# A change to a kernel

A Trainium2 kernel in Tile for eight cores. Each change is traced through the code before it is run; then its result is given, and at the end why.

## The inputs

From the reference program:

~~~python
D_MODEL = 1024
BATCH = 1
SEQ = 512
DEPTH = 2
HEAD_DIM = 64
N_HEADS_A = D_MODEL // HEAD_DIM // 2
N_GROUPS_B = D_MODEL // HEAD_DIM // 2
WIDTH_A = N_HEADS_A * HEAD_DIM
WIDTH_B = N_GROUPS_B * HEAD_DIM
MIX_WIDTH = WIDTH_A + WIDTH_B
MIX_IN_WIDTH = 3 * WIDTH_A + 2 * WIDTH_B
DILATED_PATTERNS = ((128, 1), (512, 4), (2048, 16))
SGU_CHUNK = 128
RWKV_HEADS = D_MODEL // HEAD_DIM
D_DECAY_LORA = 64
D_AAA_LORA = 64
D_MV_LORA = 32
D_GATE_LORA = 160
RWKV_GN_EPS = 64e-5
N_EXPERTS = 16
N_EXPERT_GROUPS = 4
EXPERTS_PER_GROUP = N_EXPERTS // N_EXPERT_GROUPS
TOP_K = 2
D_EXPERT = 256
N_EVEN = (DEPTH + 1) // 2
N_ODD = DEPTH // 2
RMS_EPS = 1e-6
kernel_name = 'hybrid_dilated_sgu_rwkv7_grouped_moe'
~~~

The reference program's inputs, by name, type and shape, before any split over the cores:

~~~text
x: bfloat16 [1, 512, 1024]
c: bfloat16 [1, 1024]
ada_w: bfloat16 [2, 2, 1024, 3072]
ada_b: bfloat16 [2, 2, 3072]
mix_w_in: bfloat16 [1, 1024, 2560]
mix_w_out: bfloat16 [1, 1024, 1024]
sgu_norm_g: bfloat16 [1, 512]
sgu_w: bfloat16 [1, 8, 128, 128]
sgu_b: bfloat16 [1, 8, 128]
rwkv_mu: bfloat16 [1, 6, 1024]
rwkv_w_rkv: bfloat16 [1, 3, 1024, 1024]
rwkv_w_o: bfloat16 [1, 1024, 1024]
rwkv_w0: bfloat16 [1, 1024]
rwkv_w1: bfloat16 [1, 1024, 64]
rwkv_w2: bfloat16 [1, 64, 1024]
rwkv_a0: bfloat16 [1, 1024]
rwkv_a1: bfloat16 [1, 1024, 64]
rwkv_a2: bfloat16 [1, 64, 1024]
rwkv_v0: bfloat16 [0, 1024]
rwkv_v1: bfloat16 [0, 1024, 32]
rwkv_v2: bfloat16 [0, 32, 1024]
rwkv_g1: bfloat16 [1, 1024, 160]
rwkv_g2: bfloat16 [1, 160, 1024]
rwkv_k_k: bfloat16 [1, 1024]
rwkv_k_a: bfloat16 [1, 1024]
rwkv_r_k: bfloat16 [1, 16, 64]
rwkv_ln_w: bfloat16 [1, 1024]
rwkv_ln_b: bfloat16 [1, 1024]
router_w: bfloat16 [1024, 16]
router_b: bfloat16 [16]
moe_w1: bfloat16 [2, 16, 1024, 256]
moe_w3: bfloat16 [2, 16, 1024, 256]
moe_w2: bfloat16 [2, 16, 256, 1024]
final_norm_g: bfloat16 [1024]
~~~

## The kernel

This version passes the check below. Parts that the changes do not touch are left out, as marked.

~~~python
import contextlib
from concourse import mybir
import concourse.bass as bass
BF = mybir.dt.bfloat16
F16 = mybir.dt.float16
F32 = mybir.dt.float32
I32 = mybir.dt.int32
ACT = mybir.ActivationFunctionType
ALU = mybir.AluOpType
AX = mybir.AxisListType
GROUPS = [list(range(8))]
ALL = ("core_a", "core_b", "hbm")
def input_shard_spec():
    return {
        "ada_w": (None, None, None, ALL),
        "ada_b": (None, None, ALL),
        "sgu_norm_g": (None, ALL),
        "sgu_w": (None, ALL, None, None),
        "sgu_b": (None, ALL, None),
        "rwkv_w_rkv": (None, None, None, ALL),
        "rwkv_w0": (None, ALL),
        "rwkv_w2": (None, None, ALL),
# ... lines 23 to 34 left out
def kernel(tc, ins, outs):
    nc = tc.nc
    out = outs[0]
    pids = {"v": nc.vector.partition_id(), "s": nc.sync.partition_id()}
    order = tc.manual_schedule()
    with order, tc.sbuf_pool(name="sb", bufs=1) as sb, tc.psum_pool(name="ps", bufs=7) as pp, tc.psum_pool(name="pw", bufs=1) as pw:
        Kernel(tc, nc, ins, out, sb, pp, pw, pids).run()
class Kernel:
    def __init__(self, tc, nc, ins, out, sb, pp, pw, pid):
        self.tc, self.nc, self.ins, self.out, self.sb, self.pp, self.pid = tc, nc, ins, out, sb, pp, pid
        self.cur = sb
        self.pw = pw
        self.mod = {}
        self.moew = {}
        self.adaw = {}
    def T(self, name, shape, dt=F16, tag=None):
        return self.cur.tile(shape, dt, name=name, tag=tag or name)
    def TP(self, name, shape, dt=F16, tag=None):
        return self.sb.tile(shape, dt, name=name, tag=tag or name)
    @contextlib.contextmanager
    def scope(self, name):
        with self.tc.sbuf_pool(name=name, bufs=1, reuse_waits="tile") as pool:
            self.cur = pool
            yield
        self.cur = self.sb
    def PS(self, name, shape, dt=F32):
        return self.pp.tile(shape, dt, name=name, tag="ps")
    def coll(self, dst, src, **kw):
        tc = self.tc
        with tc.collective(replica_groups=GROUPS, shared_outs=[dst], sems=1) as cc:
            n = cc.remote_dma_broadcast_einops(dst, src, remote_sem=cc.sems[0], **kw)
            cc.wait_inc(cc.sems[0], n, acquire=[dst])
    def load(self, dst, src, after=None):
        d = self.nc.sync.dma_start(out=dst, in_=src)
        if after is not None:
            info = mybir.DependencyInfo(mybir.DependencyClass.Sync, mybir.DependencyReason.DATA)
            self.tc.add_manual_dep(d.ins, after.ins.name, info, reason="prefetch behind an exchange")
        return d
    def warm(self, n, on=None, width=512):
        w = self.pw.tile([128, 512], F32, name="warm", tag="warm")
        for i in range(n):
            src = self.zero16[:, :width]
            if on is not None and i == 0:
                src = on
            self.nc.tensor.matmul(w[:, : src.shape[-1]], self.id16[:], src, start=True, stop=True)
    def consts0(self):
        nc, T = self.nc, self.T
# ... lines 82 to 84 left out
        D = T("dist", [128, 128], F32)
# ... lines 86 to 106 left out
    def consts(self):
        nc, T = self.nc, self.T
# ... lines 109 to 125 left out
        CS = T("CS", [128, 4, 128], F16)
# ... lines 127 to 136 left out
        T, D, le, g = self.T, self.D, self.le, self.nc.gpsimd
# ... lines 138 to 157 left out
        self.SUI = self.TP("SUI", [128, 2, 128], F32)
# ... lines 159 to 161 left out
        self.SUP = self.TP("SUP", [128, 64], F32)
# ... lines 163 to 169 left out
    def attention_bias(self):
        T, v, CS = self.T, self.nc.vector, self.CS
        self.BT = T("BT", [128, 512], F16)
        self.BS = T("BS", [128, 512], F16)
        v.tensor_scalar(self.BT[:], self.CT[:].rearrange("p a b -> p (a b)"), 0.0, -30000.0, ALU.is_equal, ALU.mult)
        v.tensor_scalar(self.BS[:], CS[:].rearrange("p a b -> p (a b)"), 0.0, -30000.0, ALU.is_equal, ALU.mult)
    def load_ada(self, l, s, after=None):
        t = self.TP("adaw%d%d" % (l, s), [128, 8, 384], BF, tag="adaw%d" % s)
        self.load(t[:], self.ins["ada_w"][l, s].rearrange("(p k) n -> p k n", k=8), after)
        self.adaw[l, s] = t
    def load_moe13(self, l, e, after=None):
        ins = self.ins
        if e == 0:
            self.moew[l] = [self.TP("w%d_%d" % (i, l), sh, BF, tag="mw%d" % i) for i, sh in ((1, [128, 2, 8, 256]), (3, [128, 2, 8, 256]), (2, [128, 2, 2, 1024]))]
        w1, w3, w2 = self.moew[l]
        self.load(w1[:, e], ins["moe_w1"][l, e].rearrange("(k p) n -> p k n", p=128), after)
        self.load(w3[:, e], ins["moe_w3"][l, e].rearrange("(k p) n -> p k n", p=128), after)
    def load_moe2(self, l, after=None):
        for e in range(2):
            self.load(self.moew[l][2][:, e], self.ins["moe_w2"][l, e].rearrange("(m p) c -> p m c", p=128), after)
    def loads0(self):
        T, ins, load = self.T, self.ins, self.load
        self.c_b = self.TP("c_b", [128, 8], BF)
        load(self.c_b[:], ins["c"][0].rearrange("(p k) -> p k", k=8))
        self.load_ada(0, 0)
        self.adab = T("adab", [12, 128], BF)
        load(self.adab[:], ins["ada_b"].rearrange("l s (j p) -> (l s j) p", p=128))
        self.xt = T("xt", [128, 4, 1024], BF)
        for b in range(4):
            load(self.xt[:, b, :], ins["x"][0, b * 128 : (b + 1) * 128, :])
    def load_win(self, after):
        self.win = self.T("win", [128, 8, 5, 64], BF)
        for i, seg in enumerate((0, 3, 1, 2, 4)):
            self.load(self.win[:, :, i, :], self.ins["mix_w_in"][0, :, bass.ds(self.pid["s"] * 64 + 512 * seg, 64)].rearrange("(k p) c -> p k c", p=128), after)
    def loads01(self, after):
        T, ins = self.T, self.ins
        def load(d, s_):
            self.load(d, s_, after)
# ... lines 208 to 224 left out
    def loads02(self, after):
        ins = self.ins
        def load(d, s_):
            self.load(d, s_, after)
        self.load_moe13(0, 1, after)
        vec = self.vec
        load(vec[0:48, :], ins["rwkv_mu"][0].rearrange("i (k p) -> (i k) p", p=128))
        load(vec[48:56, :], ins["final_norm_g"].rearrange("(k p) -> k p", p=128))
        for i, n in enumerate(["rwkv_w0", "rwkv_a0", "rwkv_k_k", "rwkv_k_a", "rwkv_ln_w", "rwkv_ln_b"]):
            load(vec[68 + i : 69 + i, :], ins[n][0:1])
        load(vec[74:75, :], ins["rwkv_r_k"].rearrange("a h n -> a (h n)"))
    def load_wout(self, i, after):
        wo = self.ins["mix_w_out"][0, 512 * i : 512 * i + 512].rearrange("(r p) c -> p r c", p=64)
        self.load(self.wout[64 * i : 64 * i + 64], wo, after)
    def load_wrkv(self, i, after):
        if i == 0:
            self.wrkv = self.TP("wrkv", [128, 3, 8, 128], BF)
        self.load(self.wrkv[:, i], self.ins["rwkv_w_rkv"][0, i].rearrange("(k p) n -> p k n", p=128), after)
# ... lines 243 to 255 left out
    def load_wo(self, after):
        self.wo = self.TP("wo", [128, 8, 1024], BF, tag="wproj")
        self.load(self.wo[:], self.ins["rwkv_w_o"][0].rearrange("(k p) c -> p k c", p=128), after)
    def ada_cols(self, sets, name, extra=0):
        nc, T = self.nc, self.T
        n = len(sets)
        ps = self.PS("ps_ada" + name, [128, 3 * n])
        for i, ls in enumerate(sets):
            for j in range(3):
                for k in range(8):
                    nc.tensor.matmul(ps[:, 3 * i + j : 3 * i + j + 1], self.adaw[ls][:, k, j * 128 : (j + 1) * 128],
                                     self.ca[:, k : k + 1], start=k == 0, stop=k == 7)
        mine = self.TP("ada_m" + name, [128, 3 * n + extra], F32)
        i0 = 2 * sets[0][0] + sets[0][1]
        self.ada_mine = nc.vector.tensor_tensor(mine[:, 0 : 3 * n], ps[:], self.adabT[:, 3 * i0 : 3 * (i0 + n)], ALU.add)
        return mine
    def ada_gather(self, mine, name):
        n = mine.shape[-1]
        every = self.TP("ada_e" + name, [128, 8, n], F32)
        self.coll(every[:], mine[:], repeat="R p f -> S p R f")
        return every
    def ada_part(self, sets, name):
        return self.ada_gather(self.ada_cols(sets, name), name)
    def ada_take(self, sets, every):
        nc = self.nc
        for i, ls in enumerate(sets):
            m = self.TP("mod%d%d" % ls, [128, 24], F32)
            nc.vector.tensor_copy(m[:].rearrange("p (r j) -> p r j", j=3), every[:, :, 3 * i : 3 * i + 3])
            nc.vector.tensor_scalar(m[:, 8:16], m[:, 8:16], 1.0, None, ALU.add)
            self.mod[ls] = m
    def squares(self, cs, ts, ps_ms, first, last):
        nc = self.nc
        nc.scalar.activation(self.sq[:, cs, ts], self.X[:, cs, ts], ACT.Square)
        for k in range(cs.start, cs.stop):
            nc.tensor.matmul(ps_ms, self.avg_b[:], self.sq[:, k, ts], start=first and k == cs.start, stop=last and k == cs.stop - 1)
    def rsqrt(self, out, in_, eps, scale=1.0, tmp=None):
        a = self.nc.scalar
        tmp = out if tmp is None else tmp
        a.activation(tmp, in_, ACT.Ln, bias=eps, scale=scale)
        a.activation(out, tmp, ACT.Exp, scale=-0.5)
    def table(self):
        self.nc.scalar.preload_act_table_set("natural_log_exp_and_others")
    def sigmoid(self, out, in_, tmp):
        nc = self.nc
        nc.scalar.activation(tmp, in_, ACT.Exp, scale=-1.0)
        nc.vector.tensor_scalar(tmp, tmp, 1.0, None, ALU.add)
        nc.vector.reciprocal(out, tmp)
    def shift16(self, ls):
        s = self.TP("shift%d%d" % ls, [128, 8], F16)
        self.nc.vector.tensor_copy(s[:], self.mod[ls][:, 0:8])
        return s
    def mixer0(self):
        nc, T, PS = self.nc, self.T, self.PS
        pe, v, a, g = nc.tensor, nc.vector, nc.scalar, nc.gpsimd
        W = self.win
        h0 = self.h0
        ps_qu = PS("ps_qu", [128, 512])
        ps_k = PS("ps_k", [64, 512])
# ... lines 314 to 318 left out
        def vz(t):
            for k in range(8):
                pe.matmul(ps_vz[:, t], h0[:, k, t * 128 : (t + 1) * 128], W[:, k, 3:5, :], start=k == 0, stop=k == 7)
# ... lines 322 to 362 left out
        P = []
# ... lines 364 to 381 left out
        ev = self.ada_gather(mine, "b")
# ... lines 383 to 412 left out
        sh = self.sh0 = self.shift16((0, 1))
        self.router_scale((0, 1))
        self.router_shift((0, 1))
        self.bias = [self.biases(sh, 0, 0)]
        self.warm(2)
        self.project(o_all, self.wout, (0, 0), (0, 1), sh, lambda i: None, 0)
    def router_scale(self, nxt):
        self.rws = self.TP("rws", [128, 8, 16], F32)
        self.nc.vector.tensor_tensor(self.rws[:], self.rw32[:], self.mod[nxt][:, 8:16].unsqueeze(2).to_broadcast([128, 8, 16]), ALU.mult)
    def router_shift(self, nxt):
        pe, v = self.nc.tensor, self.nc.vector
        m = self.mod[nxt]
        ps = self.PS("ps_rc", [64, 16])
        for k in range(8):
            pe.matmul(ps[:], m[:, k : k + 1].to_broadcast([128, 64]), self.rw32[:, k, :], start=k == 0, stop=k == 7)
        self.rc = self.TP("rt_c", [64, 16], F32)
        v.tensor_copy(self.rc[:], ps[:])
        return self.rc
    def project(self, o_all, w, ls, nxt, sh, then, l):
        nc, T, PS = self.nc, self.T, self.PS
        pe, v, a, g = nc.tensor, nc.vector, nc.scalar, nc.gpsimd
        m = self.mod[ls]
        scale = self.mod[nxt][:, 8:16]
# ... lines 436 to 469 left out
        H = self.TP("Hm", [128, 8, 8, 64], F16)
# ... lines 471 to 489 left out
        if l == 0:
# ... lines 491 to 493 left out
            v.tensor_scalar(self.oneka[:], self.vecT[:, 71:72], -1.0, 1.0, ALU.mult, ALU.add)
    def biases(self, sh, l, e):
        pe, v = self.nc.tensor, self.nc.vector
        w1, w3, _ = self.moew[l]
        ps = self.PS("ps_bias", [128, 4])
        for j in range(2):
            for i, w in enumerate((w1, w3)):
                for k in range(8):
                    pe.matmul(ps[:, 2 * j + i : 2 * j + i + 1], w[:, e, k, j * 128 : (j + 1) * 128], sh[:, k : k + 1], start=k == 0, stop=k == 7)
        b = self.TP("bias%d" % e, [128, 4], F32)
        v.tensor_copy(b[:], ps[:])
        return b
    def route(self, s, s2):
        nc, T, PS = self.nc, self.T, self.PS
        pe, v, a, g = nc.tensor, nc.vector, nc.scalar, nc.gpsimd
        a.activation(s2, s2, ACT.Tanh, scale=0.5)
# ... lines 510 to 536 left out
    def moe(self, l, sh):
        nc, T, PS = self.nc, self.T, self.PS
        pe, v, a, g = nc.tensor, nc.vector, nc.scalar, nc.gpsimd
        H = self.H
        w1, w3, w2 = self.moew[l]
        hid = []
        G = T("Gm", [128, 2, 8, 64], F16)
        def gates():
            gb = T("rt_gb", [128, 16, 64], F16)
            for i in range(2):
                ps = PS("ps_g", [128, 8, 64])
                for e in range(8):
                    pe.matmul(ps[:, e, :], self.gt[:, 8 * i + e : 8 * i + e + 1].to_broadcast([64, 128]), self.id16[0:64, 0:64], start=True, stop=True)
                a.activation(gb[:, 8 * i : 8 * i + 8, :], ps[:], ACT.Copy)
            self.coll(G[:], gb[:], rearrange="R p (S e) t -> S p e R t")
# ... lines 552 to 598 left out
            def mm(c, i):
                pe.matmul(pss[c][:], w2[:, i // 2, i % 2, c * 128 : (c + 1) * 128], hid[i][:, :, ts], start=i == 0, stop=i == 3)
# ... lines 601 to 621 left out
        def new(nm, part):
            return T(nm, [128, 8, 8, part[1] - part[0]], F16, tag="%s%d%d" % (nm, l, part[0]))
        def total(part):
            ts, n = slice(*part), part[1] - part[0]
            ps = PS("ps_sum", [128, 8, n])
            for r in range(8):
                pe.matmul(ps[:], self.id16[:], recvs[part][:, r], start=r == 0, stop=r == 7)
            v.tensor_tensor(self.X[:, :, ts], self.X[:, :, ts], ps[:], ALU.add)
# ... lines 630 to 645 left out
    def middle(self, parts, sends, recvs, w2_part, total, scaled, evs):
        T, PS = self.T, self.PS
        pe, v, a = self.nc.tensor, self.nc.vector, self.nc.scalar
        A, B, C = self.parts = parts
# ... lines 650 to 652 left out
        self.Hh = {p: self.Hs[p][:, :, (p[1] - p[0] if p == A else 0) :].rearrange("p k (r t) -> p k r t", t=p[1] - p[0]) for p in parts}
        def squares(p):
            ts = slice(*p)
            a.activation(self.sq[:, :, ts], self.X[:, :, ts], ACT.Square)
        def mean(p):
            pms[p] = PS("ps_ms", [128, p[1] - p[0]])
            for k in range(8):
                pe.matmul(pms[p][:], self.avg_b[:], self.sq[:, k, slice(*p)], start=k == 0, stop=k == 7)
        def norm(p):
            n = p[1] - p[0]
            rs = T("rb", [128, n], F16, tag="rb0%d" % p[0])
            rf = T("rbf", [128, n], F32, tag="rbf%d" % p[0])
            self.rsqrt(rs[:], pms[p][:], self.eps[:, 0:1], tmp=rf[:])
            v.tensor_tensor(self.h1[:, :, slice(*p)], xas[p][:], rs[:].unsqueeze(1).to_broadcast([128, 8, n]), ALU.mult)
# ... lines 667 to 669 left out
            def exchange(p):
                sem, dst = cc.sems[parts.index(p)], recvs[p][:]
                n = cc.remote_dma_broadcast_einops(dst, sends[p][:], remote_sem=sem, rearrange="R p S c t -> S p R c t")
                cc.wait_inc(sem, n, acquire=[dst])
            def gather(p):
                sem, dst = cc.sems[3 + parts.index(p)], self.Hh[p]
                n = cc.remote_dma_broadcast_einops(dst, self.h1[:, :, slice(*p)], remote_sem=sem, repeat="R p k t -> S p k R t")
                cc.wait_inc(sem, n, acquire=[dst])
# ... lines 678 to 708 left out
    def shifted(self, v, lo, hi):
        sh = self.sh1
        if hi == 64:
            self.hfull = self.TP("hfull", [128, 8, 64])
            self.hs = self.TP("hs", [128, 8, 64])
        h, hs = self.hfull, self.hs
        v.tensor_tensor(h[:, :, lo:hi], self.h1[:, :, lo:hi], sh[:].unsqueeze(2).to_broadcast([128, 8, hi - lo]), ALU.add)
        e = min(hi + 1, 64)
        v.tensor_tensor(hs[:, :, lo + 1 : e], h[:, :, lo : e - 1], h[:, :, lo + 1 : e], ALU.subtract)
    def tail(self, parts, sends, recvs, w2_part, total, scaled, evs):
        nc, T, PS = self.nc, self.T, self.PS
# ... lines 720 to 725 left out
        for n, o in own.items():
            v.tensor_reduce(o[:], self.id16[0 : 4 * n, 0 : 4 * n].rearrange("p (a t) -> p t a", t=n), AX.X, ALU.add)
        def squares(p):
            ts = slice(*p)
            a.activation(self.sq[:, :, ts], self.X[:, :, ts], ACT.Square)
        psf, pms, rss = {}, {}, {}
        def turn(p):
            n, ts = size[p], slice(*p)
            psf[p] = PS("ps_fin", [4 * n, 2, 128], F16)
            for j in range(2):
                pe.transpose(psf[p][:, j, :], xas[p][:, j], self.id16[:])
            pms[p] = PS("ps_ms", [4 * n, n])
            for k in range(8):
                pe.matmul(pms[p][:], self.avg_b[:, 0 : 4 * n], self.sq[:, k, ts], start=k == 0, stop=k == 7)
        def pick(p):
            n = size[p]
            rss[p] = T("rb", [4 * n, 1], F32, tag="rb%d" % p[0])
            junk = T("rj", [4 * n, n], F32, tag="rj%d" % p[0])
            v.scalar_tensor_tensor(junk[:], pms[p][:], 1.0, own[n][:], ALU.mult, ALU.mult, accum_out=rss[p][:])
            self.rsqrt(rss[p][:], rss[p][:], self.eps[0 : 4 * n, 0:1])
        def final(p):
            fo = T("fo", [4 * size[p], 2, 128], BF, tag="fo%d" % p[0])
            v.tensor_scalar(fo[:], psf[p][:], rss[p][:], None, ALU.mult)
            return fo
        outs = [recvs[p][:] for p in parts] + [falls[p][:] for p in parts]
        with self.tc.collective(replica_groups=GROUPS, shared_outs=outs, sems=6) as cc:
            def exchange(p):
                sem, dst = cc.sems[parts.index(p)], recvs[p][:]
                n = cc.remote_dma_broadcast_einops(dst, sends[p][:], remote_sem=sem, rearrange="R p S c t -> S p R c t")
                cc.wait_inc(sem, n, acquire=[dst])
            def gather(p, fo):
                sem, dst = cc.sems[3 + parts.index(p)], falls[p][:]
                n = cc.remote_dma_broadcast_einops(dst, fo[:].rearrange("p j c -> p (j c)"), remote_sem=sem, repeat="R p f -> S p R f")
                cc.wait_inc(sem, n, acquire=[dst])
                n = size[p]
                for q in range(4):
                    (nc.sync, nc.scalar)[q % 2 if p == parts[2] else 0].dma_start(out=out[q, p[0] : p[1]], in_=falls[p][n * q : n * q + n])
            A, B, C = parts
# ... lines 764 to 796 left out
        pr = (self.TP("w%dn" % q, [128, 8, 128]), self.TP("w%dm" % q, [128, 8, 128]))
# ... lines 798 to 801 left out
    def lora_weights(self):
        self.lorm = self.TP("lorm", [128, 8, 288])
        for i, lo, hi in ((1, 0, 64), (4, 64, 128), (5, 128, 288)):
            mu = self.vecT[:, 8 * i : 8 * i + 8].unsqueeze(2).to_broadcast([128, 8, hi - lo])
            self.nc.gpsimd.tensor_tensor(self.lorm[:, :, lo:hi], self.lora1[:, :, lo:hi], mu, ALU.mult)
    def mixer1_bias(self):
        PS, pe, v, sh = self.PS, self.nc.tensor, self.nc.vector, self.sh1
        ps_b = PS("ps_b3", [128, 4])
        for q in range(3):
            for k in range(8):
                pe.matmul(ps_b[:, q : q + 1], self.wrkv[:, q, k, :], sh[:, k : k + 1], start=k == 0, stop=k == 7)
        self.b3 = b3 = self.TP("b3", [128, 4], F32)
        v.tensor_copy(b3[:, 0:3], ps_b[:, 0:3])
        v.tensor_tensor(b3[:, 3:4], b3[:, 1:2], self.vecT[:, 70:71], ALU.mult)
    def mixer1_start(self):
        PS, pe = self.PS, self.nc.tensor
        self.p3 = [PS(n, [128, 8, 64]) for n in ("ps_r1", "ps_k1")] + [self.pw.tile([128, 8, 64], F32, name="ps_v1", tag="warm")]
        for p in self.p3:
            pe.matmul(p[:].rearrange("p r t -> p (r t)"), self.id16[:], self.zero16[:], start=True, stop=False, skip_group_check=True)
    def mixer1(self):
        nc, T, PS, vec = self.nc, self.T, self.PS, self.vecT
        pe, v, a, g = nc.tensor, nc.vector, nc.scalar, nc.gpsimd
        W0, A0, KK, KA, LW, LB, RK = (vec[:, 68 + i : 69 + i] for i in range(7))
        Hs, m10, b3 = self.Hs, self.mod[1, 0], self.b3
        parts, Hh = self.parts, self.Hh
        A, B, C = parts
        pr_, pk, pv = self.p3
        Wr, Wk, Wv = self.W
        before = Hs[A][:, :, A[1] - A[0] - 1 : 8 * (A[1] - A[0]) : A[1] - A[0]]
        v.tensor_scalar(before[:, :, 0:1], self.sh1[:].unsqueeze(2), -1.0, None, ALU.mult)
        def proj(p, W, part, mid=None, which=(0, 1)):
            lo, hi = part
            if 0 in which:
                for k in range(8):
                    pe.matmul(p[:, :, lo:hi], W[0][:, k], Hh[part][:, k], start=False, stop=False, skip_group_check=True)
            if 1 not in which:
                return
            if mid:
                mid()
            e = min(hi + 1, 64)
            for k in range(8):
                pe.matmul(p[:, :, lo + 1 : e], W[1][:, k], Hh[part][:, k, :, 0 : e - lo - 1], start=False, stop=part == C and k == 7, skip_group_check=True)
            if part == A:
                for k in range(8):
                    pe.matmul(p[:, :, 0:1], W[1][:, k], before[:, k].unsqueeze(2), start=False, stop=False, skip_group_check=True)
        h, hs = self.hfull, self.hs
        self.shifted(v, *C)
        hpm = T("hprevm", [128, 8, 8], F32)
        hp = T("hprev", [128, 8], F32)
        v.tensor_tensor(hpm[:], before, self.mine8[:].unsqueeze(1).to_broadcast([128, 8, 8]), ALU.mult)
        v.tensor_reduce(hp[:], hpm[:], AX.X, ALU.add)
        v.tensor_tensor(hp[:], hp[:], m10[:, 0:8], ALU.add)
        v.tensor_tensor(hs[:, :, 0:1], hp[:].unsqueeze(2), h[:, :, 0:1], ALU.subtract)
        proj(pk, Wk, A, which=(0,))
        ps = PS("ps_l", [128, 3, 64])
        groups = [(0, 64, 0), (64, 128, 64), (128, 256, 0), (256, 288, 0)]
        pe.matmul(ps[:].rearrange("p i t -> p (i t)"), self.id16[:], self.zero16[:, 0:192], start=True, stop=False, skip_group_check=True)
        for L, x_ in ((self.lora1, h), (self.lorm, hs)):
            for i, (lo, hi, p0) in enumerate(groups):
                for k in range(8):
                    pe.matmul(ps[p0 : p0 + hi - lo, max(0, i - 1), :], L[:, k, lo:hi], x_[:, k, :], start=False, stop=k == 7 and x_ is hs, skip_group_check=True)
        hid = T("lhid", [128, 3, 64])
        g.memset(hid[:, 2, :], 0.0)
        E1 = T("E1", [128, 8, 66])
        g.memset(E1[:, :, 1:2], 1.0)
        a.preload_act_table_set("sigmoid_and_others")
        a.activation(hid[0:64, 0, :], ps[0:64, 0, :], ACT.Tanh)
        a.activation(hid[:, 1, :], ps[:, 1, :], ACT.Sigmoid)
        a.activation(hid[0:32, 2, :], ps[0:32, 2, :], ACT.Sigmoid)
        v.tensor_copy(hid[64:128, 0, :], ps[64:128, 0, :])
        hid_all = T("lhid_all", [128, 8, 3, 64])
        self.coll(hid_all[:], hid[:], repeat="R p i t -> S p R i t")
        proj(pk, Wk, A, which=(1,))
        proj(pk, Wk, B)
        proj(pk, Wk, C, which=(0,))
        ps_k = pk[:].rearrange("p r t -> p (r t)")
        ps_w = PS("ps_w", [128, 512])
        i0 = pe.matmul(ps_w[:], self.wa2[0:64], hid_all[0:64, :, 0, :], start=True, stop=True)
# ... lines 880 to 882 left out
        pe.matmul(ps_a[:], self.wa2[64:128], hid_all[64:128, :, 0, :], start=True, stop=True)
        proj(pk, Wk, C, which=(1,))
        sw = T("sw", [128, 512], F32)
        a.activation(sw[:], ps_w[:], ACT.Sigmoid, bias=W0)
        kk = T("kk", [128, 512])
        a.activation(kk[:], ps_k, ACT.Identity, scale=KK, bias=b3[:, 3:4])
        at = T("at", [128, 512])
        a.activation(at[:], ps_a[:], ACT.Sigmoid, bias=A0)
        self.table()
        c = T("cum", [128, 512], F32)
        v.tensor_tensor_scan(c[:], self.reset[:].rearrange("p a b -> p (a b)"), sw[:], 0.0, ALU.mult, ALU.add)
        c3 = c[:].rearrange("p (a b) -> p a b", b=64)
        sq = T("kk2", [128, 512], BF)
        v.tensor_tensor(sq[:], kk[:], kk[:], ALU.mult)
        ps_n = PS("ps_n", [128, 512])
        proj(pr_, Wr, A)
        proj(pr_, Wr, B, lambda: pe.matmul(ps_n[:], self.bdb16[:], sq[:], start=True, stop=True))
        proj(pr_, Wr, C)
        proj(pv, Wv, A)
        chat = T("chat", [128, 8, 64], F32)
        g.tensor_tensor(chat[:], c3[:, :, 63:64].to_broadcast([128, 8, 64]), c3, ALU.subtract)
        KD = 0.6065306597126334
        E2 = T("E2", [128, 512], BF)
        E4 = T("E4", [128, 512])
        rn = T("rn", [128, 512], F32)
        a.activation(rn[:], ps_n[:], ACT.Ln, bias=self.eps[:, 3:4], scale=float(2.0**20))
        a.activation(rn[:], rn[:], ACT.Exp, bias=self.eps[:, 2:3], scale=-0.5)
        a.activation(E1[:, :, 2:66], c3, ACT.Exp, scale=-KD)
        a.activation(E2[:], c[:], ACT.Exp, scale=KD)
        k2 = T("k2", [128, 512])
        v.tensor_scalar(k2[:], at[:], KA, self.oneka[:], ALU.mult, ALU.add)
        v.scalar_tensor_tensor(kk[:], rn[:], 1e12, kk[:], ALU.min, ALU.mult)
        AR = T("AR", [128, 4, 2, 128])
        Eb = E1[:].rearrange("p (a c) t -> p a c t", c=2)
        split = "p (a c t) -> p a c t"
        Bt = T("Bt", [128, 512], BF)
        bb = T("bb", [128, 512])
        v.tensor_tensor(bb[:], kk[:], at[:], ALU.mult)
        v.tensor_tensor(AR[:, :, 0].rearrange("p a (c t) -> p a c t", c=2), kk[:].rearrange(split, c=2, t=64), Eb[:, :, :, 1:65], ALU.mult)
        v.tensor_tensor(Bt[:], bb[:], E2[:], ALU.mult)
        a.activation(E4[:], chat[:].rearrange("p a b -> p (a b)"), ACT.Exp, scale=-KD)
        rT = T("rT", [128, 512])
        a.activation(rT[:], pr_[:].rearrange("p r t -> p (r t)"), ACT.Identity, bias=b3[:, 0:1])
        Dc = T("Dc", [128, 8], F32)
        a.activation(Dc[:], c3[:, :, 63], ACT.Exp, scale=-KD)
        Kt = T("Kt", [128, 512], BF)
        Bh = T("Bh", [128, 512])
        Kh = T("Kh", [128, 512])
        vT = T("vT", [128, 512])
        def tokmajor(nm, src):
            p = PS("ps_t" + nm, [128, 4, 128], F16)
            for t in range(4):
                pe.transpose(p[:, t, :], AR[:, t, 0, :] if src is None else src[:, t * 128 : (t + 1) * 128], self.id16[:])
            return p
        Btok, Ktok, Vtok = (T(x + "tok", [128, 4, 128]) for x in "BKV")
        U0, W0t = (T(x, [128, 4, 2, 64]) for x in ("U0", "W0"))
        CP = [slice(64 * cc, 64 * cc + 64) for cc in range(2)]
        PR, MR = ([T("P%s%d" % (n, h_), [128, 4, 128]) for h_ in range(2)] for n in ("R", "M"))
        MA, PT, Pm = ([T("%s%d" % (n, h_), [128, 4, 64]) for h_ in range(2)] for n in ("MA", "PT", "Pm"))
        Sn = [T("S0", [128, 4, 64], tag="Sn%d0" % h_) for h_ in range(2)]
        def pair(dst, L, i, h_):
            hp = CP[h_]
            p = PS("ps_pair", [128, 4, 128])
            for tb in range(4):
                pe.matmul(p[:, tb], L[hp, tb * 128 : (tb + 1) * 128], AR[hp, tb, i], start=True, stop=True)
            v.tensor_tensor(dst[h_][:], p[:], self.SUI[:, i, :].unsqueeze(1).to_broadcast([128, 4, 128]), ALU.mult)
        def pair_a(dst, L, h_, mask):
            hp = CP[h_]
            p = PS("ps_pa", [128, 4, 64])
            for tb in range(4):
                for cc in range(2):
                    t0 = tb * 128 + cc * 64
                    pe.matmul(p[CP[cc], tb], L[hp, t0 : t0 + 64], AR[hp, tb, 0, CP[cc]], start=True, stop=True)
            v.tensor_tensor(dst[h_][:], p[:], mask.unsqueeze(1).to_broadcast([128, 4, 64]), ALU.mult)
        def normal(h_):
            p = PS("ps_L", [128, 4, 64], F16)
            for tb in range(4):
                for cp in CP:
                    pe.transpose(p[cp, tb, :], PT[h_][cp, tb, :], self.id16[cp, cp])
            a.activation(Pm[h_][:], p[:], ACT.Copy)
        def product(p, x, y):
            for tb in range(4):
                for cp in CP:
                    pe.matmul(p[cp, tb, :], x[cp, tb, :], y[cp, tb, :], start=True, stop=True)
        def start_sum(h_):
            g.tensor_tensor(Sn[h_][:], PT[h_][:], self.idp[:].unsqueeze(1).to_broadcast([128, 4, 64]), ALU.add)
        def square(h_, lev):
            pm, pt = Pm[h_], PT[h_]
            npt = npm = None
            p3 = PS("ps_pm", [128, 4, 64])
            product(p3, pt, pm)
            npm = T("Pmn", [128, 4, 64], tag="Pmn%d%d" % (h_, lev % 3))
            if h_:
                v.tensor_copy(npm[:], p3[:])
            else:
                a.activation(npm[:], p3[:], ACT.Copy)
            if lev < 4:
                p2 = PS("ps_pt", [128, 4, 64])
                product(p2, pm, pt)
                npt = T("PTn", [128, 4, 64], tag="PTn%d%d" % (h_, lev % 3))
                a.activation(npt[:], p2[:], ACT.Copy)
            Pm[h_], PT[h_] = npm, npt
        def grow(h_, lev):
            p = PS("ps_S", [128, 4, 64])
            product(p, Pm[h_], Sn[h_])
            n = T("Sn", [128, 4, 64], tag="Sn%d%d" % (h_, lev % 2))
            v.tensor_tensor(n[:], p[:], Sn[h_][:], ALU.add)
            Sn[h_] = n
        def wstart():
            p = PS("ps_mv", [128, 4, 2, 64])
            for h_ in range(2):
                for tb in range(4):
                    for cp in CP:
                        pe.matmul(p[cp, tb, h_, :], MA[h_][cp, tb, :], Vtok[cp, tb, CP[h_]], start=True, stop=True)
            a.activation(W0t[:], p[:], ACT.Copy)
        pair_a(PT, Bt, 0, self.SUP[:])
        pair_a(PT, Bt, 1, self.SUP[:])
        proj(pv, Wv, B, which=(0,))
        normal(0)
        normal(1)
        start_sum(0)
        start_sum(1)
        v.scalar_tensor_tensor(k2[:], ps_k, b3[:, 1:2], k2[:], ALU.add, ALU.mult)
        GT = [T("GT%d" % cc, [128, 4, 128]) for cc in range(2)]
        g.memset(GT[0][:], 0.0)
        g.tensor_tensor(Bh[:], bb[:], E4[:], ALU.mult)
        proj(pv, Wv, B, which=(1,))
        square(0, 0)
        square(1, 0)
        v.tensor_tensor(Kt[:], k2[:], E2[:], ALU.mult)
        v.tensor_tensor(AR[:, :, 1].rearrange("p a (c t) -> p a c t", c=2), rT[:].rearrange(split, c=2, t=64), Eb[:, :, :, 2:66], ALU.mult)
        mine = self.ada_cols([(1, 1)], "d")
        i0 = self.ada_mine
        self.load_wo(i0)
        self.load_moe13(1, 1, i0)
        self.load_moe2(1, i0)
        ev = self.ada_gather(mine, "d")
        g.tensor_tensor(Kh[:], k2[:], E4[:], ALU.mult)
        pr = T("pr", [128, 512])
        bdrk = T("bdrk", [128, 128])
        g.tensor_tensor(pr[:], rT[:], k2[:], ALU.mult)
        g.tensor_scalar(bdrk[:], self.bd16[:], RK, None, ALU.mult)
        bv = T("bv", [128, 512])
        for lev in range(1, 6):
            for h_ in range(2):
                grow(h_, lev)
                if lev < 5:
                    square(h_, lev)
            if lev == 1:
                proj(pv, Wv, C)
                a.activation(vT[:], pv[:].rearrange("p r t -> p (r t)"), ACT.Identity, bias=b3[:, 2:3])
            if lev == 2:
                pair_a(MA, Kt, 0, self.SUP[:])
                pair_a(MA, Kt, 1, self.SUP[:])
                p = PS("ps_tV", [128, 4, 128])
                for tb in range(4):
                    pe.matmul(p[:, tb, :], vT[:, tb * 128 : (tb + 1) * 128], self.cen16[:], start=True, stop=True)
                a.activation(Vtok[:], p[:], ACT.Copy)
            if lev == 3:
                a.activation(U0[:].rearrange("p t h n -> p t (h n)"), tokmajor("A", None)[:], ACT.Copy, scale=-1.0)
                pair(PR, Bt, 1, 0)
            if lev == 4:
                wstart()
                a.activation(Btok[:], tokmajor("B", Bh)[:], ACT.Copy)
                pair(PR, Bt, 1, 1)
        a.activation(Ktok[:], tokmajor("K", Kh)[:], ACT.Copy)
        U2, W2 = ([T("%s%d" % (n, q), [128, 2, 2, 64]) for q in range(2)] for n in ("Uf", "Wf"))
        def solve(p, src, q):
            for t in range(2):
                for h_ in range(2):
                    for cp in CP:
                        pe.matmul(p[cp, t, h_, :], Sn[h_][cp, 2 * q + t, :], src[cp, 2 * q + t, h_, :], start=True, stop=True)
        for q in range(2):
            p = PS("ps_u", [128, 2, 2, 64])
            solve(p, U0, q)
            v.tensor_copy(U2[q][:], p[:])
            p = PS("ps_uw", [128, 2, 2, 64])
            solve(p, W0t, q)
            a.activation(W2[q][:], p[:], ACT.Copy)
        Hc = [[T("Hc%d%d" % (q, cc), [128, 2, 64]) for cc in range(2)] for q in range(2)]
        bdb = self.bd[:].unsqueeze(1).to_broadcast([128, 2, 128])
        def trans(cc, q):
            p = PS("ps_gt", [128, 2, 128])
            for t in range(2):
                pe.matmul(p[:, t], U2[q][CP[cc], t].rearrange("p h n -> p (h n)"), Btok[CP[cc], 2 * q + t, :], start=True, stop=True)
            ts = slice(2 * q, 2 * q + 2)
            if cc:
                v.tensor_tensor(GT[1][:, ts], p[:], bdb, ALU.mult)
            else:
                for hp in CP:
                    a.activation(GT[0][hp, ts, hp], p[hp, :, hp], ACT.Copy)
        def inject(cc, q):
            p = PS("ps_hc", [128, 2, 64])
            cp = CP[cc]
            for h_ in range(2):
                hp = CP[h_]
                for t in range(2):
                    tb = 2 * q + t
                    pe.matmul(p[hp, t, :], Btok[cp, tb, hp], W2[q][cp, t, h_, :], start=True, stop=False)
                    pe.matmul(p[hp, t, :], Ktok[cp, tb, hp], Vtok[cp, tb, hp], start=False, stop=True)
            a.activation(Hc[q][cc][:], p[:], ACT.Copy)
        trans(1, 0)
        inject(0, 0)
        inject(1, 0)
        trans(0, 0)
        trans(1, 1)
        inject(0, 1)
        inject(1, 1)
        trans(0, 1)
        gT, g2T, bf = (T(n, [128, 512]) for n in ("gT", "g2T", "bvf"))
        Q = T("Q", [128, 4, 128])
        def read(q):
            p = PS("ps_q1", [128, 2, 128])
            for h_ in range(2):
                for t in range(2):
                    pe.matmul(p[CP[h_], t, :], U2[q][:, t, h_, :], PR[h_][:, 2 * q + t, :], start=True, stop=True)
            ts = slice(2 * q, 2 * q + 2)
            v.tensor_tensor(Q[:, ts], p[:], AR[:, ts, 1, :], ALU.add)
        def gate():
            ps_g = PS("ps_g1", [128, 512])
            pe.matmul(ps_g[:], self.g2[:, 0], hid_all[:, :, 1, :], start=True, stop=False)
            pe.matmul(ps_g[:], self.g2[0:32, 1], hid_all[0:32, :, 2, :], start=False, stop=True)
            a.activation(gT[:], ps_g[:], ACT.Copy)
            a.activation(g2T[:], ps_g[:], ACT.Copy, scale=LW)
        def bonus():
            ps_b = PS("ps_b", [128, 512])
            pe.matmul(ps_b[:], bdrk[:], pr[:], start=True, stop=True)
            a.activation(bf[:], ps_b[:], ACT.Copy)
            g.tensor_tensor(bv[:], bf[:], vT[:], ALU.mult)
        yt = []
        def start(q):
            ps_y = PS("ps_yw", [128, 2, 128])
            yt.append(ps_y)
            pe.matmul(ps_y[:].rearrange("p a b -> p (a b)"), self.id16[:], self.zero16[:, 0:256], start=True, stop=False, skip_group_check=True)
        def within(tb):
            for h_ in range(2):
                pe.matmul(yt[tb // 2][CP[h_], tb % 2], Vtok[:, tb, CP[h_]], MR[h_][:, tb, :], start=False, stop=False, skip_group_check=True)
        oT = T("oT1", [128, 8, 64])
        o2 = oT[:].rearrange("p s t -> p (s t)")
        def inner(tb):
            q, t = tb // 2, tb % 2
            for h_ in range(2):
                hp = CP[h_]
                pe.matmul(yt[q][hp, t], W2[q][:, t, h_, :], PR[h_][:, tb, :], start=False, stop=False, skip_group_check=True)
        def squares(lo, hi):
            y = yt[lo // 256][:].rearrange("p a b -> p (a b)")[:, lo % 256 : lo % 256 + hi - lo]
            y2 = T("y2", [128, hi - lo], BF, tag="y2%d" % lo)
            a.activation(y2[:], y, ACT.Square)
            yg = T("yg", [128, hi - lo], tag="yg%d" % lo)
            v.tensor_tensor(yg[:], y, g2T[:, lo:hi], ALU.mult)
            return lo, hi, yg, y2
        def variance(lo, hi, yg, y2):
            ps_v2 = PS("ps_var", [128, hi - lo])
            pe.matmul(ps_v2[:], self.bda16[:], y2[:], start=True, stop=True)
            rf = T("rv", [128, hi - lo], F32, tag="rv%d" % lo)
            rv = T("rv16", [128, hi - lo], tag="rv16%d" % lo)
            self.rsqrt(rv[:], ps_v2[:], self.eps[:, 1:2], tmp=rf[:])
            return yg, rv
        def finish(parts):
            for lo, hi, yg, rv in parts:
                v.tensor_tensor(yg[:], yg[:], rv[:], ALU.mult)
            for lo, hi, yg, rv in parts:
                v.tensor_tensor(o2[:, lo:hi], yg[:], bv[:, lo:hi], ALU.add)
        st = {1: Hc[0][0][:, 0, :]}
        def outer(ch):
            tb, cc = ch // 2, ch % 2
            for hp in CP:
                pe.matmul(yt[ch // 4][hp, tb % 2, CP[cc]], st[ch][hp], Q[hp, tb, CP[cc]], start=False, stop=ch % 4 == 3 and hp is CP[1], skip_group_check=True)
        for ch in range(1, 7):
            tb, cc = ch // 2, ch % 2
            p = PS("ps_sc", [128, 64])
            pe.matmul(p[:], self.id16[:], Hc[tb // 2][cc][:, tb % 2, :], start=True, stop=False)
            pe.matmul(p[:], GT[cc][:, tb, :], st[ch], start=False, stop=True)
            st[ch + 1] = T("Sst", [128, 64], tag="Sst%d" % ch)
            v.scalar_tensor_tensor(st[ch + 1][:], st[ch], Dc[:, ch : ch + 1], p[:], ALU.mult, ALU.add)
            st[ch + 1] = st[ch + 1][:]
            if ch == 1:
                read(0)
                pair(MR, Kt, 1, 0)
                pair(MR, Kt, 1, 1)
            if ch == 2:
                bonus()
                start(0)
                inner(0)
                outer(1)
            if ch == 3:
                read(1)
                gate()
                inner(1)
                within(0)
                within(1)
                outer(2)
                outer(3)
            if ch == 4:
                v.scalar_tensor_tensor(bv[:], bv[:], LB, gT[:], ALU.add, ALU.mult)
                y_a = squares(0, 256)
                start(1)
                inner(2)
                within(2)
                outer(4)
            if ch == 5:
                y_a = variance(*y_a)
                outer(5)
                inner(3)
                within(3)
                y_b = squares(256, 384)
                self.ada_take([(1, 1)], ev)
                sh = self.shift16((1, 1))
                self.router_scale((1, 1))
            if ch == 6:
                outer(6)
        outer(7)
        y_c = squares(384, 512)
        y_b = variance(*y_b)
        y_c = variance(*y_c)
        finish([(0, 256, *y_a)])
        finish([(256, 384, *y_b), (384, 512, *y_c)])
        self.router_shift((1, 1))
        self.bias = [self.biases(sh, 1, 0)]
        o_all = T("o_all1", [128, 8, 64])
        self.coll(o_all[:], oT[:], rearrange="R p S t -> S p R t")
        self.project(o_all, self.wo, (1, 0), (1, 1), sh, lambda i: None, 1)
        return sh
    def first(self):
        nc, T, PS = self.nc, self.T, self.PS
        pe, v, a, g = nc.tensor, nc.vector, nc.scalar, nc.gpsimd
        self.loads0()
# ... lines 1210 to 1219 left out
        v.tensor_copy(self.adabT[:], psa[:])
        ev = self.ada_part([(0, 0)], "a")
        self.consts_late()
        i0 = self.ada_mine
# ... lines 1224 to 1235 left out
        v.tensor_tensor(ss[:, 3:4], ss[:, 3:4], ss[:, 4:5], ALU.add)
        self.rsqrt(ss[:, 0:4], ss[:, 0:4], self.eps[:, 0:1], scale=1.0 / 1024)
        for b in range(4):
            v.tensor_scalar(dg[:, b], self.id16[:], ss[:, b : b + 1], None, ALU.mult)
# ... lines 1240 to 1252 left out
    def run(self):
        with self.scope("s0"):
            self.first()
        with self.scope("s1"):
            self.moe(0, self.sh0)
        with self.scope("s2"):
            sh = self.mixer1()
        with self.scope("s3"):
            self.moe(1, sh)
~~~

## The check

Each version is built for the chip and then run in the instruction-level simulator with its race detector on. The run must end, and the outputs must be finite and agree with the reference within bounds. A version can fail by a data race, a semaphore race, a deadlock, NaN or inf, wrong values, a read of memory that it has not written, or a refusal by the build. The simulator fills memory that was never written with NaN and refuses most reads of bytes that still belong to an earlier tile. Tile gives a tile its slot at its first write; tiles of one tag take their slots in the order in which the code first writes them, while other ready work may be reordered; a deadlock over slots is found when the kernel is built.

## Change 1, to the kernel above

~~~diff
--- before.py
+++ after.py
@@ -864,6 +864,8 @@
         g.memset(hid[:, 2, :], 0.0)
         E1 = T("E1", [128, 8, 66])
         g.memset(E1[:, :, 1:2], 1.0)
+        GT = [T("GT%d" % cc, [128, 4, 128]) for cc in range(2)]
+        g.memset(GT[0][:], 0.0)
         a.preload_act_table_set("sigmoid_and_others")
         a.activation(hid[0:64, 0, :], ps[0:64, 0, :], ACT.Tanh)
         a.activation(hid[:, 1, :], ps[:, 1, :], ACT.Sigmoid)
@@ -898,7 +900,7 @@
         proj(pr_, Wr, A)
         proj(pr_, Wr, B, lambda: pe.matmul(ps_n[:], self.bdb16[:], sq[:], start=True, stop=True))
         proj(pr_, Wr, C)
-        proj(pv, Wv, A)
+        proj(pv, Wv, A, which=(0,))
         chat = T("chat", [128, 8, 64], F32)
         g.tensor_tensor(chat[:], c3[:, :, 63:64].to_broadcast([128, 8, 64]), c3, ALU.subtract)
         KD = 0.6065306597126334
@@ -972,7 +974,7 @@
             p3 = PS("ps_pm", [128, 4, 64])
             product(p3, pt, pm)
             npm = T("Pmn", [128, 4, 64], tag="Pmn%d%d" % (h_, lev % 3))
-            if h_:
+            if h_ and lev < 4:
                 v.tensor_copy(npm[:], p3[:])
             else:
                 a.activation(npm[:], p3[:], ACT.Copy)
@@ -995,57 +997,56 @@
                     for cp in CP:
                         pe.matmul(p[cp, tb, h_, :], MA[h_][cp, tb, :], Vtok[cp, tb, CP[h_]], start=True, stop=True)
             a.activation(W0t[:], p[:], ACT.Copy)
-        pair_a(PT, Bt, 0, self.SUP[:])
-        pair_a(PT, Bt, 1, self.SUP[:])
-        proj(pv, Wv, B, which=(0,))
-        normal(0)
-        normal(1)
-        start_sum(0)
-        start_sum(1)
-        v.scalar_tensor_tensor(k2[:], ps_k, b3[:, 1:2], k2[:], ALU.add, ALU.mult)
-        GT = [T("GT%d" % cc, [128, 4, 128]) for cc in range(2)]
-        g.memset(GT[0][:], 0.0)
-        g.tensor_tensor(Bh[:], bb[:], E4[:], ALU.mult)
-        proj(pv, Wv, B, which=(1,))
-        square(0, 0)
-        square(1, 0)
-        v.tensor_tensor(Kt[:], k2[:], E2[:], ALU.mult)
-        v.tensor_tensor(AR[:, :, 1].rearrange("p a (c t) -> p a c t", c=2), rT[:].rearrange(split, c=2, t=64), Eb[:, :, :, 2:66], ALU.mult)
         mine = self.ada_cols([(1, 1)], "d")
         i0 = self.ada_mine
         self.load_wo(i0)
         self.load_moe13(1, 1, i0)
         self.load_moe2(1, i0)
         ev = self.ada_gather(mine, "d")
-        g.tensor_tensor(Kh[:], k2[:], E4[:], ALU.mult)
+        pair_a(PT, Bt, 0, self.SUP[:])
+        pair_a(PT, Bt, 1, self.SUP[:])
+        proj(pv, Wv, A, which=(1,))
+        normal(0)
+        normal(1)
+        start_sum(0)
+        start_sum(1)
+        v.scalar_tensor_tensor(k2[:], ps_k, b3[:, 1:2], k2[:], ALU.add, ALU.mult)
+        proj(pv, Wv, B, which=(0,))
+        square(0, 0)
+        square(1, 0)
+        proj(pv, Wv, B, which=(1,))
+        v.tensor_tensor(Kt[:], k2[:], E2[:], ALU.mult)
+        g.tensor_tensor(AR[:, :, 1].rearrange("p a (c t) -> p a c t", c=2), rT[:].rearrange(split, c=2, t=64), Eb[:, :, :, 2:66], ALU.mult)
         pr = T("pr", [128, 512])
         bdrk = T("bdrk", [128, 128])
         g.tensor_tensor(pr[:], rT[:], k2[:], ALU.mult)
         g.tensor_scalar(bdrk[:], self.bd16[:], RK, None, ALU.mult)
-        bv = T("bv", [128, 512])
+        g.tensor_tensor(Bh[:], bb[:], E4[:], ALU.mult)
+        g.tensor_tensor(Kh[:], k2[:], E4[:], ALU.mult)
+        bv, bf = (T(n, [128, 512]) for n in ("bv", "bvf"))
         for lev in range(1, 6):
             for h_ in range(2):
                 grow(h_, lev)
                 if lev < 5:
                     square(h_, lev)
             if lev == 1:
-                proj(pv, Wv, C)
-                a.activation(vT[:], pv[:].rearrange("p r t -> p (r t)"), ACT.Identity, bias=b3[:, 2:3])
-            if lev == 2:
+                proj(pv, Wv, C, which=(0,))
                 pair_a(MA, Kt, 0, self.SUP[:])
                 pair_a(MA, Kt, 1, self.SUP[:])
+            if lev == 2:
+                proj(pv, Wv, C, which=(1,))
+                a.activation(vT[:], pv[:].rearrange("p r t -> p (r t)"), ACT.Identity, bias=b3[:, 2:3])
+            if lev == 3:
+                a.activation(U0[:].rearrange("p t h n -> p t (h n)"), tokmajor("A", None)[:], ACT.Copy, scale=-1.0)
                 p = PS("ps_tV", [128, 4, 128])
                 for tb in range(4):
                     pe.matmul(p[:, tb, :], vT[:, tb * 128 : (tb + 1) * 128], self.cen16[:], start=True, stop=True)
                 a.activation(Vtok[:], p[:], ACT.Copy)
-            if lev == 3:
-                a.activation(U0[:].rearrange("p t h n -> p t (h n)"), tokmajor("A", None)[:], ACT.Copy, scale=-1.0)
-                pair(PR, Bt, 1, 0)
             if lev == 4:
                 wstart()
                 a.activation(Btok[:], tokmajor("B", Bh)[:], ACT.Copy)
-                pair(PR, Bt, 1, 1)
         a.activation(Ktok[:], tokmajor("K", Kh)[:], ACT.Copy)
+        pair(PR, Bt, 1, 0)
         U2, W2 = ([T("%s%d" % (n, q), [128, 2, 2, 64]) for q in range(2)] for n in ("Uf", "Wf"))
         def solve(p, src, q):
             for t in range(2):
@@ -1059,6 +1060,9 @@
             p = PS("ps_uw", [128, 2, 2, 64])
             solve(p, W0t, q)
             a.activation(W2[q][:], p[:], ACT.Copy)
+        pair(PR, Bt, 1, 1)
+        ps_b = PS("ps_b", [128, 512])
+        pe.matmul(ps_b[:], bdrk[:], pr[:], start=True, stop=True)
         Hc = [[T("Hc%d%d" % (q, cc), [128, 2, 64]) for cc in range(2)] for q in range(2)]
         bdb = self.bd[:].unsqueeze(1).to_broadcast([128, 2, 128])
         def trans(cc, q):
@@ -1081,6 +1085,13 @@
                     pe.matmul(p[hp, t, :], Btok[cp, tb, hp], W2[q][cp, t, h_, :], start=True, stop=False)
                     pe.matmul(p[hp, t, :], Ktok[cp, tb, hp], Vtok[cp, tb, hp], start=False, stop=True)
             a.activation(Hc[q][cc][:], p[:], ACT.Copy)
+        mraw = [T("mraw%d" % h_, [128, 4, 128], F32) for h_ in range(2)]
+        def pair_m(h_):
+            p = PS("ps_pair", [128, 4, 128])
+            for tb in range(4):
+                pe.matmul(p[:, tb], Kt[CP[h_], tb * 128 : (tb + 1) * 128], AR[CP[h_], tb, 1], start=True, stop=True)
+            a.activation(mraw[h_][:], p[:], ACT.Copy)
+            g.tensor_tensor(MR[h_][:], mraw[h_][:], self.SUI[:, 1, :].unsqueeze(1).to_broadcast([128, 4, 128]), ALU.mult)
         trans(1, 0)
         inject(0, 0)
         inject(1, 0)
@@ -1089,7 +1100,7 @@
         inject(0, 1)
         inject(1, 1)
         trans(0, 1)
-        gT, g2T, bf = (T(n, [128, 512]) for n in ("gT", "g2T", "bvf"))
+        gT, g2T = (T(n, [128, 512]) for n in ("gT", "g2T"))
         Q = T("Q", [128, 4, 128])
         def read(q):
             p = PS("ps_q1", [128, 2, 128])
@@ -1104,11 +1115,6 @@
             pe.matmul(ps_g[:], self.g2[0:32, 1], hid_all[0:32, :, 2, :], start=False, stop=True)
             a.activation(gT[:], ps_g[:], ACT.Copy)
             a.activation(g2T[:], ps_g[:], ACT.Copy, scale=LW)
-        def bonus():
-            ps_b = PS("ps_b", [128, 512])
-            pe.matmul(ps_b[:], bdrk[:], pr[:], start=True, stop=True)
-            a.activation(bf[:], ps_b[:], ACT.Copy)
-            g.tensor_tensor(bv[:], bf[:], vT[:], ALU.mult)
         yt = []
         def start(q):
             ps_y = PS("ps_yw", [128, 2, 128])
@@ -1147,7 +1153,7 @@
         def outer(ch):
             tb, cc = ch // 2, ch % 2
             for hp in CP:
-                pe.matmul(yt[ch // 4][hp, tb % 2, CP[cc]], st[ch][hp], Q[hp, tb, CP[cc]], start=False, stop=ch % 4 == 3 and hp is CP[1], skip_group_check=True)
+                pe.matmul(yt[ch // 4][hp, tb % 2, CP[cc]], st[ch][hp], Q[hp, tb, CP[cc]], start=False, stop=False, skip_group_check=True)
         for ch in range(1, 7):
             tb, cc = ch // 2, ch % 2
             p = PS("ps_sc", [128, 64])
@@ -1157,39 +1163,38 @@
             v.scalar_tensor_tensor(st[ch + 1][:], st[ch], Dc[:, ch : ch + 1], p[:], ALU.mult, ALU.add)
             st[ch + 1] = st[ch + 1][:]
             if ch == 1:
+                a.activation(bf[:], ps_b[:], ACT.Copy)
+                g.tensor_tensor(bv[:], bf[:], vT[:], ALU.mult)
                 read(0)
-                pair(MR, Kt, 1, 0)
-                pair(MR, Kt, 1, 1)
+                pair_m(0)
             if ch == 2:
-                bonus()
+                pair_m(1)
+                read(1)
                 start(0)
+                outer(1)
                 inner(0)
-                outer(1)
             if ch == 3:
-                read(1)
                 gate()
+                g.tensor_scalar(bv[:], bv[:], LB, None, ALU.add)
+                g.tensor_tensor(bv[:], bv[:], gT[:], ALU.mult)
                 inner(1)
-                within(0)
-                within(1)
                 outer(2)
                 outer(3)
             if ch == 4:
-                v.scalar_tensor_tensor(bv[:], bv[:], LB, gT[:], ALU.add, ALU.mult)
+                start(1)
+                within(0)
+                within(1)
                 y_a = squares(0, 256)
-                start(1)
                 inner(2)
-                within(2)
                 outer(4)
             if ch == 5:
                 y_a = variance(*y_a)
+                within(2)
                 outer(5)
+                y_b = squares(256, 384)
+            if ch == 6:
                 inner(3)
                 within(3)
-                y_b = squares(256, 384)
-                self.ada_take([(1, 1)], ev)
-                sh = self.shift16((1, 1))
-                self.router_scale((1, 1))
-            if ch == 6:
                 outer(6)
         outer(7)
         y_c = squares(384, 512)
@@ -1197,6 +1202,9 @@
         y_c = variance(*y_c)
         finish([(0, 256, *y_a)])
         finish([(256, 384, *y_b), (384, 512, *y_c)])
+        self.ada_take([(1, 1)], ev)
+        sh = self.shift16((1, 1))
+        self.router_scale((1, 1))
         self.router_shift((1, 1))
         self.bias = [self.biases(sh, 1, 0)]
         o_all = T("o_all1", [128, 8, 64])
~~~

### Trace

1. The hunks in order.
 - a: `GT` tiles and `g.memset(GT[0][:], 0.0)` move up beside `E1`.
 - b: `proj(pv, Wv, A)` becomes `which=(0,)`.
 - c: `square` sends `npm` of h_=1, lev=4 to ScalarE.
 - d: `ada_cols`, the loads and `ada_gather` move before `pair_a`; `proj(pv, …)` pieces are redistributed; `AR[:, :, 1]` moves to GpSimd; `Bh`, `Kh` and `bf` move; the level hooks shift.
 - e: `pair(PR, …)` moves around `solve`, and `ps_b` is written early (tag `ps`).
 - f: `mraw` (F32, two tiles) and `pair_m` are new.
 - g: `bf` leaves the `gT` tuple, and `bonus` goes.
 - h: `outer` has `stop=False`.
 - i: the chunk loop is reordered and the `bv` finish moves to GpSimd.
 - j: `ada_take`, `shift16` and `router_scale` move after `finish`.

2. Hunk a. Does anything overwrite `GT[0]` between the memset and `trans(0, q)`? The only writers are the memset and `a.activation(GT[0][hp, ts, hp], …)`, which fills the diagonal blocks for ts 0:2 and 2:4. The off-diagonal zeros survive, and `GT[1][:, ts]` is written whole by `trans(1, q)`.

3. Hunks b and d, the `pv` sum. Required contributions are W[0] and W[1] over A, B and C, plus `before` for column 0. In the new order, A(0) comes before `ada_cols`, A(1) after the two `pair_a`, then B(0), B(1), C(0) at lev 1 and C(1) at lev 2. With `which=(1,)` the first `if` is skipped and the `part == A` block still runs. Each occurs once. The bank was opened with a `start=True` zero matmul over all 512 columns, and every later matmul is `start=False`, so interleaving with other banks does not matter. `vT` reads `pv` after C(1), in the same lev 2 hook. Complete.

4. Levels 1 to 5. `pair_a(MA, Kt, …)` at lev 1 needs `Kt`, written by VectorE before the loop from the finished `k2`, and `AR[:, :, 0]`, written earlier. `Vtok` at lev 3 needs `vT` from lev 2. `wstart` at lev 4 reads MA and Vtok, both written. `tokmajor("B", Bh)` at lev 4 and `tokmajor("K", Kh)` after the loop find Bh and Kh written before the loop. `PR[0]` needs `AR[:, :, 1]`, and `pair(PR, Bt, 1, 0)` now follows the loop. No read precedes its writer.

5. GpSimd legality. The moved `AR[:, :, 1]` product reads `rT` and `E1` and writes `AR`, all SBUF. `g.tensor_scalar(bv[:], bv[:], LB, None, ALU.add)` takes a `[128, 1]` column of `vecT`, the form that `bdrk` uses with RK. In `pair_m`, could GpSimd touch PSUM, which the Trainium skill's PSUM page forbids? `a.activation(mraw[h_][:], p[:], ACT.Copy)` evacuates first, and the GpSimd multiply reads `mraw` and `SUI`, both in SBUF. All 4 x 128 columns of `p` are written by four matmuls, so `mraw` is full. Values equal the former `pair(MR, Kt, 1, h_)`.

6. Hunk d, the exchange. Does `ada_cols([(1, 1)], "d")` use anything produced later? It reads `adaw[1, 1]`, `ca` and `adabT`, none written by the lines it passes. The collectives keep their order: `hid_all`, then `ada_ed`, then `o_all1`. `load_wo` and the MoE loads still wait on `i0`, through `ada_mine`; the tiles sharing `wproj` and `mw*` had their earlier uses in preceding phases. `ev` is persistent (`TP`), so `ada_take` after `finish` still reads it, before `router_shift` and `biases`.

7. PSUM slots, seven under tag `ps`. At the moved `ada_cols`, `ps_k` is still live until the `k2` instruction, and `ps_r1` until `rT`. Before that `k2` instruction, new first writes are ps_ada, two ps_pa and two ps_L. If slots had to rotate by index, counting ps_r1=0, ps_k1=1, ps_ms=2, ps_l=3, ps_w=4, ps_a=5, ps_n=6, ps_ada=7, the first ps_pa would be 8 and fall on ps_k's slot; VectorE would then reach its ps_pa multiply before `k2`. Tile instead allocates from a pool of free slots: ps_l, ps_w, ps_a, ps_n and ps_ada free through their readers, none of which depends on `k2`. The count omits any tile in lines 880 to 882 other than ps_a.

8. `ps_b` held long. It is written before `trans(1, 0)` and read at ch=1 by `a.activation(bf[:], ps_b[:], ACT.Copy)`. Between come eight trans/inject tiles and the first ps_sc. With one slot held, six remain; each trans or inject tile frees at its own ScalarE or VectorE evacuation, which needs only earlier matmul results. No cycle under free-slot allocation. Later, `yt[0]` lives with ps_sc, ps_g1 and `yt[1]`; `yt[1]` with ps_sc and ps_var. Well below seven.

9. The `yt` sums. `start(0)` at ch=2, then outer(1), inner(0); ch=3 inner(1), outer(2), outer(3); ch=4 within(0), within(1), then `squares(0, 256)`. Chunks 0 to 3 are complete. `start(1)` has its own bank, so its clear spares `yt[0]`. For tb=2: inner(2), outer(4), within(2), outer(5), then `squares(256, 384)`, complete. For tb=3: inner(3), within(3), outer(6), outer(7), then `squares(384, 512)`. Q for tb 2 and 3 comes from `read(1)` at ch=2, before outer(4). MR is filled at ch 1 and 2, before within at ch 4.

10. Hunk h. With no `stop=True` at all on `yt`, is the read refused? The PSUM page says that on hardware `last_mm` has no observable effect and a synchronised mid-group read is allowed; every matmul into `yt` here carries `skip_group_check=True`. The old `squares(256, 384)` already read `yt[1]` while outer(7), which carried the stop, was pending. TensorE then writes inner(3) into that bank while ScalarE and VectorE read; Tile orders same-bank accesses of two engines in one tensor.

11. The `bv` chain. bf at ch=1, bv = bf*vT, plus LB, then times `gT` after `gate()` at ch=3. It reproduces (bv + LB) * gT with one extra fp16 rounding. `g2T` from the same `gate()` precedes every `squares`. ScalarE copies for `mraw` and h_=1 at lev 4 use Copy, already used in that table phase.

12. Space: the only new tiles are `mraw`, 2 x 128 x 4 x 4 = 4096 bytes per partition; the total cannot be formed because several parts are left out.

13. Weighing. No ordering or coverage fault remains. The riskiest new access is `ps_b` kept across nine later `ps` tiles, with the early ps_ada beside live `ps_k`; allocation from free slots closes both. A builder rotating strictly would deadlock, which is the main residual doubt. The forecast is a pass.

Verdict before the run: it passes the check (chance of passing: 79 in 100).

### Result

The version passed the check.

## Why change 1 passed

A near version produced NaN or inf:

~~~text
concourse.bass_interp.WorkerFailure: Worker process crashed during simulation: 7 (exit code 1)
Worker 7 raised bass_rust.NonfiniteError: mraw0_2228 has 1 nonfinite elements, 0.00152587890625%
~~~

From that version to this one:

~~~diff
--- before.py
+++ after.py
@@ -1086,5 +1086,5 @@
                     pe.matmul(p[hp, t, :], Ktok[cp, tb, hp], Vtok[cp, tb, hp], start=False, stop=True)
             a.activation(Hc[q][cc][:], p[:], ACT.Copy)
-        mraw = [T("mraw%d" % h_, [128, 4, 128]) for h_ in range(2)]
+        mraw = [T("mraw%d" % h_, [128, 4, 128], F32) for h_ in range(2)]
         def pair_m(h_):
             p = PS("ps_pair", [128, 4, 128])
~~~

The break was easiest in `pair_m`. ScalarE now writes the PSUM product to `mraw` before the `SUI` multiply. It forms `Kt` columns, carrying `E2` = exp(+KD·c), against `AR[..., 1]`, carrying `E1` = exp(-KD·c). Where the source token lies later in the chunk than the target, the factor is exp(KD·Δc). `c` sums up to 64 sigmoids, so the exponent can reach 0.6065·64, about 38.8; fp16 ends at 65504, about exp(11.1). `SUI`'s fill is left out, but those non-causal entries are presumably the ones it zeroes, and zero times inf would be NaN.

`mraw = [T("mraw%d" % h_, [128, 4, 128], F32) ...]` keeps them finite. In the near version `T` fell back to its default `dt=F16`. Its message fits: `mraw0` holds 128·4·128 = 65536 elements, and 0.00152587890625% is exactly one of them, on worker 7. Which entry overflowed is not printed; a masked one is likely. The removed `pair(MR, Kt, 1, 0)` had masked straight from fp32 PSUM, so it needed no such tile. The rule, that an unmasked intermediate must hold its own range, comes from the code and the message.

On a chip. No chip run of this version is shown, and a pass in the simulator leaves that open.

The trace in hindsight. The forecast was right. The deciding place was step 5, and it is incomplete: it checked engine, memory and coverage of `mraw`, but never asked what range the unmasked product needs or why `F32` is written there. Step 13 ranked `ps_b` riskiest, while the near run failed at `mraw`.

Recounts hold: nine `ps` tiles between write and read of `ps_b`, 4096 bytes for `mraw`, and `pv` receiving each contribution once. Step 7's strict-rotation doubt and step 10's missing stop are settled for the build and simulator by the pass. Step 6 on `wproj` and `mw*`, step 7 on the hidden lines and step 12's total rested on left-out lines.

To carry over. When a change evacuates a masked PSUM product before the mask is applied, check the range of the unmasked values, including the entries to be zeroed, against the intermediate tile's dtype and the helper's default dtype.
